# A change to a kernel

A Trainium2 kernel in raw Bass. Each change is traced through the code before it is run; then its result is given, and at the end why.

## The inputs

From the reference program:

~~~python
D_MODEL = 2048
BATCH = 1
SEQ = 256
DEPTH = 1
N_MEM = 256
EPS = 1e-6
DA_HEADS = 8
DA_QK_DIM = 64
DA_V_DIM = 2 * DA_QK_DIM
DA_ROT_DIM = DA_QK_DIM // 4
ROPE_THETA = 500000.0
Q_BLOCK = 128
RET_HEADS = 8
RET_QK_DIM = 64
RET_V_DIM = 128
RET_ROT_BASE = 10000.0
RET_CHUNK = 128
MEM_HEADS = 4
MEM_HEAD_DIM = 256
D_FF = 256 * (-(-(8 * D_MODEL) // (3 * 256)))
DA_Q_W = DA_HEADS * 2 * DA_QK_DIM
DA_K_W = DA_HEADS * 2 * DA_QK_DIM
DA_V_W = DA_HEADS * DA_V_DIM
RET_Q_W = RET_HEADS * RET_QK_DIM
RET_K_W = RET_HEADS * RET_QK_DIM
RET_V_W = RET_HEADS * RET_V_DIM
RET_G_W = RET_HEADS * RET_V_DIM
MEM_W = MEM_HEADS * MEM_HEAD_DIM
N_BRANCH = 3
GATE_W = N_BRANCH * D_MODEL
IN_SIZES = (DA_Q_W, DA_K_W, DA_V_W, RET_Q_W, RET_K_W, RET_V_W, RET_G_W, MEM_W, GATE_W)
IN_COLS = DA_Q_W + DA_K_W + DA_V_W + RET_Q_W + RET_K_W + RET_V_W + RET_G_W + MEM_W + GATE_W
kernel_name = 'hybrid_diffattn_retention_memxattn_swiglu'
_drawn_inputs = setup_inputs
def setup_inputs(seed: int = 0) -> dict:
    key = jax.random.key(seed)
    ks = jax.random.split(key, 32)
    f32 = jnp.float32
    def w(k, shape, fan_in):
        return jax.random.normal(k, shape, f32) * (fan_in ** -0.5)
    def gain(k, shape):
        return 1.0 + 0.02 * jax.random.normal(k, shape, f32)
    L, D = DEPTH, D_MODEL
    return {
        'x': jax.random.normal(ks[0], (BATCH, SEQ, D), f32),
        'mem': jax.random.normal(ks[1], (BATCH, N_MEM, D), f32),
        'positions': jnp.broadcast_to(jnp.arange(SEQ, dtype=jnp.int32)[None, :], (BATCH, SEQ)),
        'attn_norm_g': gain(ks[2], (L, D)),
        'w_in': w(ks[3], (L, D, IN_COLS), D),
        'da_q_norm_g': gain(ks[4], (L, DA_QK_DIM)),
        'da_k_norm_g': gain(ks[5], (L, DA_QK_DIM)),
        'da_lambda_q1': 0.1 * jax.random.normal(ks[6], (L, DA_QK_DIM), f32),
        'da_lambda_k1': 0.1 * jax.random.normal(ks[7], (L, DA_QK_DIM), f32),
        'da_lambda_q2': 0.1 * jax.random.normal(ks[8], (L, DA_QK_DIM), f32),
        'da_lambda_k2': 0.1 * jax.random.normal(ks[9], (L, DA_QK_DIM), f32),
        'da_subln_g': gain(ks[10], (L, DA_V_DIM)),
        'ret_norm_g': gain(ks[11], (L, RET_V_DIM)),
        'mem_norm_g': gain(ks[12], (L, D)),
        'w_mem_kv': w(ks[13], (L, D, 2 * MEM_W), D),
        'mem_q_norm_g': gain(ks[14], (L, MEM_HEAD_DIM)),
        'mem_k_norm_g': gain(ks[15], (L, MEM_HEAD_DIM)),
        'w_o_da': w(ks[16], (L, DA_V_W, D), DA_V_W),
        'w_o_ret': w(ks[17], (L, RET_V_W, D), RET_V_W),
        'w_o_mem': w(ks[18], (L, MEM_W, D), MEM_W),
        'w_out': w(ks[19], (L, D, D), D),
        'ffn_norm_g': gain(ks[20], (L, D)),
        'w_ffn_gate': w(ks[21], (L, D, D_FF), D),
        'w_ffn_up': w(ks[22], (L, D, D_FF), D),
        'w_ffn_down': w(ks[23], (L, D_FF, D), D_FF),
    }
def setup_inputs(seed=0):
    import zlib
    import numpy as np
    out = dict(_drawn_inputs(seed))
    spreads = {}
    factors = {'attn_norm_g': 2.802,
     'da_q_norm_g': 7.353,
     'da_k_norm_g': 6.263,
     'da_lambda_q1': 5.128,
     'da_lambda_k2': 8.0,
     'da_subln_g': 5.853,
     'ret_norm_g': 8.0,
     'mem_norm_g': 8.0,
     'mem_q_norm_g': 8.0,
     'mem_k_norm_g': 8.0,
     'ffn_norm_g': 4.287}
    for name, (base, spread) in spreads.items():
        noise = np.random.default_rng([zlib.crc32(name.encode()), seed]).standard_normal(out[name].shape)
        drawn = base * np.exp(spread * noise) if base else spread * noise
        out[name] = __import__('jax').numpy.asarray(drawn.astype(out[name].dtype))
    for name, factor in factors.items():
        out[name] = (out[name] * factor).astype(out[name].dtype)
    return out
~~~

## The kernel

This version passes the check below. Parts that the changes do not touch are left out, as marked.

~~~python
from contextlib import ExitStack
import numpy as np
import concourse.bass as bass
from concourse import mybir
F32 = mybir.dt.float32
F32R = mybir.dt.float32r
I32 = mybir.dt.int32
ALU = mybir.AluOpType
ACT = mybir.ActivationFunctionType
AX = mybir.AxisListType
P = 128
D = 2048
TB = 2
TOK = TB * P
NCOL = 512
KD = D // P
# ... lines 17 to 22 left out
D_FF = 5632
NF = D_FF // NCOL
DA_Q0, DA_K0, DA_V0 = 0, 1024, 2048
RT_Q0, RT_K0, RT_V0, RT_G0 = 3072, 3584, 4096, 5120
MQ0, GATE0 = 6144, 7168
# ... lines 28 to 36 stand in the diff
TWO_PI = (6.28125, 0.0019350051879882812, 3.019916050173085e-07)
ROUND = 12582912.0
def shape_constants():
    da = np.float32(DA_THETA) ** (-np.arange(DA_ROT // 2, dtype=np.float32) * np.float32(2.0) / np.float32(DA_ROT))
# ... lines 41 to 43 left out
def program(nc, x, mem, positions, w_in, da_q_norm_g, da_k_norm_g, da_lambda_q1, da_lambda_k1,
# ... lines 45 to 48 left out
    NROT = DA_ROT // 2 + RT_D // 2
    R1 = DA_ROT // 2
    with ExitStack() as ctx:
        def sb(name, shape, dt=F32):
# ... lines 53 to 70 stand in the diff
        g_cols = sb("g_cols", [P, 3 * KD])
        g_da = sb("g_da", [P, 2, DA_D])
        g_mem = sb("g_mem", [P, 2, MEM_D])
# ... lines 74 to 90 left out
        row_rstd = sb("row_rstd", [P, 3, TB])
        mx = sb("mx", [P, 4, 2])
        nmx = sb("nmx", [P, 4, 2])
# ... lines 94 to 99 stand in the diff
        pT = qn_flat[:, 0:768].rearrange("p (j c) -> p j c", j=2)
        osb = pm_flat[:, 0:512].rearrange("p (a c) -> p a c", a=2)
        ret_prod = pm_flat[:, 0:512].rearrange("p (n c) -> p n c", n=4)
# ... lines 103 to 105 left out
        tanh_g = qn[:, :, :, P:2 * P]
# ... lines 107 to 112 left out
        gt = proj[:, :, MQ0:MQ0 + NCOL]
        sg = proj[:, :, MQ0 + NCOL:MQ0 + 2 * NCOL]
        acc = [ctx.enter_context(nc.psum_tensor(f"acc{i}", [P, TB, NCOL], F32)) for i in range(2)]
        at = ctx.enter_context(nc.psum_tensor("at", [P, 4, 512], F32))
        loaded = [sem(f"loaded{i}") for i in range(RING)]
        hi_done, lo_done = sem("hi_done"), sem("lo_done")
        pair_used = sem("pair_used")
        acc_free = [sem(f"acc_free{i}") for i in range(2)]
        mem_in, x_in = [sem(f"mem_in{i}") for i in range(TB)], [sem(f"x_in{i}") for i in range(TB)]
        memT_in = [sem(f"memT_in{i}") for i in range(len(MEM_PIECES))]
        xT_in = [sem(f"xT_in{i}") for i in range(4)]
        x_again = sem("x_again")
        const_in = sem("const_in")
        gains_in = sem("gains_in")
        zeroed, masks = sem("zeroed"), sem("masks")
        row_sq, row_sum, row_mean, row_root = sem("row_sq"), sem("row_sum"), sem("row_mean"), sem("row_root")
        row_half = sem("row_half")
        col_ps, col_hi, col_lo = sem("col_ps"), sem("col_hi"), sem("col_lo")
        setup_v, setup_a = sem("setup_v"), sem("setup_a")
        end_done, end_added = sem("end_done"), sem("end_added")
        out_done = sem("out_done")
        def phase_sems(tag, names):
            return {n: sem(f"{tag}_{n}") for n in names}
        M = phase_sems("mem", "squared summed mean root normed values turned copied scored maxed negmax exped recip "
                              "weighed pT_ps pT ov hi lo".split())
        A = phase_sems("da", "squared summed mean root scaled gained rprod rot turned copied scored masked maxed "
                             "negmax exped recip lrecip second mixed pT_ps pT ov osq osum omean oroot onorm oT_ps "
                             "hi lo".split())
        R = phase_sems("ret", "decays tanh rprod rot turned copied scored weighed ov osq osum omean oroot onorm gmul "
# ... lines 142 to 147 stand in the diff
        w_in2, w_kv2, w_out2 = w_in[0], w_mem_kv[0], w_out[0]
        w_g2, w_u2, w_d2 = w_ffn_gate[0], w_ffn_up[0], w_ffn_down[0]
        @block.sync
        def _(sp):
            def load(w, row0, col0, g, s):
                if not (isinstance(g, int) and g < RING):
                    sp.wait_ge(lo_done, g - RING + 1)
                sp.dma_start(raw[:, s % RING], tiles(w, row0, col0)).then_inc(loaded[s % RING], 16)
            def load_chunk(w, row0, col0, g, s, n=KD // 2):
                for k in range(n):
                    load(w, row0 + 2 * P * k, col0, g + k, s + k)
            def const(dst, src, done):
                sp.dma_start(dst, src).then_inc(done, 16)
            def transposed(dst, src, k0, k1, done):
                sp.dma_start(dst[:, k0 // 8, k0 % 8:(k1 - 1) % 8 + 1, :],
                             src[k0 * P:k1 * P, :].rearrange("(k p) c -> p k c", p=P)).then_inc(done, 16)
            def mem_piece(n):
                transposed(memT, mem_t, *MEM_PIECES[n], memT_in[n])
            def rows(c0, src, t, done):
                sp.dma_start(proj[:, t, c0:c0 + D], src[0, t * P:(t + 1) * P, :]).then_inc(done[t], 16)
# ... lines 168 to 170 left out
            for g in range(1, 32):
# ... lines 172 to 177 left out
                if g in (21, 23, 24, 26):
                    n = (21, 23, 24, 26).index(g)
                    sp.wait_ge(row_sq, 2)
# ... lines 181 to 193 left out
            for gate, wo, g0 in ((GATE_MEM, w_o_mem, G_MB), (GATE_DA, w_o_da, G_DB), (GATE_RT, w_o_ret, G_RB)):
                with sp.Fori(1, 5) as n:
                    load_chunk(w_in2, 0, n * NCOL + (gate - NCOL), n * 12 + (g0 - 12), 0)
                    load_chunk(wo[0], 0, n * NCOL - NCOL, n * 12 + (g0 - 4), 8, 4)
                if gate == GATE_DA:
                    sp.wait_ge(A["lo"], 4)
                    for t in range(TB):
                        sp.dma_start(proj[:, t, 0:D], x[0, t * P:(t + 1) * P, :]).then_inc(x_again, 16)
            with sp.Fori(0, 4) as n:
# ... lines 203 to 222 stand in the diff
        def _(pool):
            nc.gpsimd.memset(ident[:], 0.0).then_inc(zeroed, 1)
            nc.gpsimd.memset(mask[:], 0.0).then_inc(zeroed, 1)
# ... lines 226 to 245 left out
            with pool.Fori(0, MEM_H) as i:
                head_roots(M["mean"], M["root"], i, 4)
            with pool.Fori(0, 4) as i:
                head_roots(A["mean"], A["root"], i, 16)
                head_roots(A["omean"], A["oroot"], i, 4)
# ... lines 251 to 256 stand in the diff
                act.wait_ge(loaded[s % RING],
                            (g // RING + 2) * 16 if isinstance(g, int) else g * 4 + (32 - 4 * (s % RING)))
                act.wait_ge(pair_used, g + 1)
                act.activation(w_hi[:, s % RING], raw[:, s % RING], ACT.Copy).then_inc(hi_done, 1)
            def row_squares(k, t, ready, c0):
                act.wait_ge(ready, 16)
                if k == 0:
                    act.wait_ge(col_lo, KD)
                else:
                    act.wait_ge(row_sq, t + 1)
                act.activation(proj[:, t, 2 * D:3 * D], proj[:, t, c0:c0 + D], ACT.Square,
                               accum_out=row_ss[:, k, t:t + 1]).then_inc(row_sq, 1)
            def high_input(norm, ks, dst, src):
                for k in ks:
                    act.activation(dst[:, k, :], src[:, k // 8, k % 8, :], ACT.Copy,
                                   scale=g_cols[:, norm * KD + k:norm * KD + k + 1]).then_inc(col_hi, 1)
            def high_columns(n0, ks, dst, scale, shift=0):
                for k in ks:
                    act.wait_ge(col_ps, n0 + k + 1 - 2 * KD)
                    act.activation(dst[:, (k + shift) % KD, :], at[:, k % 4, 0:TOK], ACT.Copy,
                                   scale=scale(k)).then_inc(col_hi, 1)
            def evacuate(g, p, norm, dst):
                act.wait_ge(pair_used, g + 1)
                for t in range(TB):
                    e = act.activation(dst[:, t], acc[p][:, t, :], ACT.Copy, scale=row_rstd[:, norm, t:t + 1])
                e.then_inc(acc_free[p], 1)
            act.wait_ge(zeroed, 4)
            act.activation(nmx[:, 0, 0:1], minus_half[:, 0:1], ACT.Copy)
            for s in range(RING):
                act.wait_ge(loaded[s], 16)
                act.activation(w_hi[:, s], raw[:, s], ACT.Copy).then_inc(hi_done, 1)
# ... lines 288 to 315 left out
            for s in range(16):
# ... lines 317 to 320 left out
                if s in (7, 15):
                    c0 = MQ0 + (s // 8) * NCOL
# ... lines 323 to 410 left out
            with act.Fori(0, 4) as i:
                for s in range(12):
                    if s == 0:
                        for j in range(2):
                            e = act.activation(dec[:, j, 0:256], rel[:], ACT.Exp,
                                               scale=sc[:, ds(i * 2 + (NROT + j), 1)])
                        e.then_inc(R["decays"], 1)
                        act.activation(tanh_g, proj[:, :, ds(i * 256 + RT_G0, 256)].rearrange(
                                           "p t (j d) -> p t j d", j=2), ACT.Tanh,
                                       scale=0.5).then_inc(R["tanh"], 1)
# ... lines 421 to 428 left out
                    if s == 10:
                        act.wait_ge(R["oT_ps"], i + 1)
                        act.activation(oT_hi[:, ds(i * 2, 2), :], at[:, 0, :].rearrange("p (a b) -> p a b", a=2),
                                       ACT.Copy).then_inc(R["hi"], 1)
# ... lines 433 to 443 left out
            def residual_squares(n):
                act.wait_ge(acc_free[n % 2], U_OUT + n // 2 + 2)
                act.wait_ge(row_sq, 4 + 2 * n)
                for t in range(TB):
                    act.activation(kvm[:, t, 0:NCOL], proj[:, t, n * NCOL:(n + 1) * NCOL], ACT.Square,
                                   accum_out=x2_ss[:, t, n:n + 1]).then_inc(row_sq, 1)
            def residual_columns(n):
                high_columns(3 * KD, range(4 * n, 4 * n + 4), hT_hi, lambda k: g_cols[:, 2 * KD + k:2 * KD + k + 1])
            for s in range(32):
                if s == 2:
                    high_columns(2 * KD, range(12, KD), oT_hi, lambda k: 0.5, 8)
                if s >= 8 and s % 8 == 1:
                    residual_squares(s // 8 - 1)
                if s >= 8 and s % 8 == 2:
# ... lines 458 to 496 stand in the diff
                ins.then_inc(s, 1)
                v.wait_ge(s, value)
            def low(g, s):
                v.wait_ge(hi_done, g + (RING + 1))
                v.tensor_tensor(w_lo[:, s % RING], raw[:, s % RING], w_hi[:, s % RING].bitcast(F32),
                                ALU.subtract).then_inc(lo_done, 1)
            def row_means(k):
                for t in range(TB):
                    v.wait_ge(row_sq, 2 * k + t + 1)
                    v.tensor_scalar(row_ms[:, k, t:t + 1], row_ss[:, k, t:t + 1], 1.0 / D, EPS, ALU.mult,
                                    ALU.add).then_inc(row_mean, 1)
            def low_columns(n0, ks, dst, hi, scale, shift=0):
                for k in ks:
                    v.wait_ge(col_hi, n0 + k + 1)
                    v.scalar_tensor_tensor(out=dst[:, (k + shift) % KD, :], in0=at[:, k % 4, 0:TOK], scalar=scale(k),
                                           in1=hi[:, (k + shift) % KD, :].bitcast(F32), op0=ALU.mult,
                                           op1=ALU.subtract).then_inc(col_lo, 1)
            def low_input(norm, ks, dst, hi, src):
                for k in ks:
                    v.wait_ge(col_hi, norm * KD + k + 1)
                    v.scalar_tensor_tensor(out=dst[:, k, :], in0=src[:, k // 8, k % 8, :],
                                           scalar=g_cols[:, norm * KD + k:norm * KD + k + 1],
                                           in1=hi[:, k, :].bitcast(F32), op0=ALU.mult,
                                           op1=ALU.subtract).then_inc(col_lo, 1)
            def mean_squares(src, n, width, i, X, summed, mean):
                step(v.tensor_reduce(ss[:, 0:n], src, AX.X, ALU.add), X[summed], i + 1)
                v.tensor_scalar(ms[:, 0:n], ss[:, 0:n], 1.0 / width, EPS, ALU.mult, ALU.add).then_inc(X[mean], 1)
            for p in range(2):
                v.nop().then_inc(acc_free[p], 1)
            for s in range(RING):
                v.wait_ge(hi_done, s + 1)
                v.tensor_tensor(w_lo[:, s], raw[:, s], w_hi[:, s].bitcast(F32), ALU.subtract).then_inc(lo_done, 1)
# ... lines 529 to 639 left out
            def gated(i, s, g0, u0, first, n0):
                if s == 11:
                    v.wait_ge(pair_used, i * 12 + (g0 + 12))
                    v.wait_ge(acc_free[0], i + (u0 + 2))
                    dst = kvm[:, :, ds(i * NCOL, NCOL)]
# ... lines 645 to 705 left out
            with v.Fori(0, 4) as i:
                for s in range(12):
                    if s == 0:
                        H = RT_D // 2
                        for t in range(TB):
# ... lines 711 to 716 left out
                            dst = qn[:, t, :, 0:128].rearrange("p k (j d) -> p k j d", j=2)
# ... lines 718 to 733 left out
                    if s == 7:
# ... lines 735 to 752 left out
                        v.tensor_tensor(o4, o4, tanh_g, ALU.mult).then_inc(R["gated"], 1)
                    if s == 10:
                        v.wait_ge(R["hi"], i + 1)
                        v.tensor_tensor(oT_lo[:, ds(i * 2, 2), :], at[:, 0, :].rearrange("p (a b) -> p a b", a=2),
                                        oT_hi[:, ds(i * 2, 2), :].bitcast(F32), ALU.subtract).then_inc(R["lo"], 1)
# ... lines 758 to 769 left out
            def residual(g, p, dst):
                v.wait_ge(pair_used, g + 1)
                v.tensor_tensor(dst, acc[p][:], dst, ALU.add).then_inc(acc_free[p], 1)
            v.wait_ge(x_again, 32)
            def residual_columns(n):
                low_columns(3 * KD, range(4 * n, 4 * n + 4), hT_lo, hT_hi,
                            lambda k: g_cols[:, 2 * KD + k:2 * KD + k + 1])
            for s in range(32):
                if s == 2:
                    low_columns(2 * KD, range(12, KD), oT_lo, oT_hi, lambda k: 0.5, 8)
                if s >= 8 and s % 8 == 2:
                    residual_columns(s // 8 - 1)
                if s % 8 == 7:
# ... lines 783 to 801 stand in the diff
                if s == 3:
                    v.wait_ge(row_sq, 4 + 8)
# ... lines 804 to 840 stand in the diff
                tok = slice(t * P, (t + 1) * P)
                for n, (a, w) in enumerate(((hi, w_hi), (hi, w_lo), (lo, w_hi))):
                    e = pe.matmul(acc[p][:, t, :], a[:, k0 + k, tok], w[:, s % RING, k, :],
                                  start=first and k == 0 and n == 0, stop=last and k == 1 and n == 2)
                return e
            def pair(g, s, hi, lo, k0, p, first, last, col=None):
                pe.wait_ge(lo_done, g + 1)
                if col is not None:
                    pe.wait_ge(col_lo, col)
# ... lines 850 to 853 left out
            def chunk_pair(g, s, hi, lo, k0, kk, nk, u, p, col=None):
                if kk == 0:
                    pe.wait_ge(acc_free[p], u + 1)
                e = pair(g, s, hi, lo, k0 + 2 * kk, p, kk == 0, kk == nk - 1, col)
                e.then_inc(pair_used, 1)
            def turn(out, src):
                return pe.transpose(out, src, ident[:])
            def turn_columns(n0, ks, src, c0):
                for k in ks:
                    pe.wait_ge(col_lo, n0 + k - 3)
# ... lines 864 to 998 left out
            for s in range(12):
# ... lines 1000 to 1002 left out
                if 1 <= s <= 4:
                    turn_columns(2 * KD, range(2 * s - 2, 2 * s), kvm, 0)
            turn_columns(2 * KD, range(8, 12), kvm, 0)
            for s in range(32):
                chunk_pair(G_OUT + s, s, oT_hi, oT_lo, 8 - 16 * (s % 8 > 3), s % 8, 8, U_OUT + s // 16, (s // 8) % 2,
                           2 * KD + 2 * s + 2 if s < 8 else None)
                if s == 1:
                    pe.wait_ge(merged, 8)
                    turn_columns(2 * KD, range(12, KD), kvm, 0)
                if s >= 8 and s % 8 == 0:
# ... lines 1013 to 1055 stand in the diff
        'mem_k_norm_g', 'w_o_da', 'w_o_ret', 'w_o_mem', 'w_out', 'w_ffn_gate', 'w_ffn_up', 'w_ffn_down']
def kernel(**inputs):
    import concourse.bacc as _bacc
# ... lines 1059 to 1075 left out
~~~

## The check

Each version is built for the chip and then run in the instruction-level simulator with its race detector on. The run must end, and the outputs must be finite and agree with the reference within bounds. A version can fail by a data race, a semaphore race, a deadlock, NaN or inf, wrong values, a read of memory that it has not written, or a refusal by the build. The simulator fills memory that was never written with NaN and refuses most reads of bytes that still belong to an earlier tile.

## Change 1, to the kernel above

~~~diff
--- before.py
+++ after.py
@@ -28,9 +28,14 @@
 GATE_DA, GATE_RT, GATE_MEM = GATE0, GATE0 + D, GATE0 + 2 * D
 RING = 4
 G_KV, G_MQ, G_PROJ, G_MB, G_DB, G_RB, G_OUT, G_F0, G_F = 0, 32, 48, 144, 192, 240, 288, 320, 336
-G_END = G_F + 24 * (NF - 1)
 U_KV, U_MQ, U_PROJ, U_MB, U_DB, U_RB, U_OUT, U_F0, U_F = 0, 2, 3, 9, 13, 17, 21, 23, 24
-U_END = U_F + 3 * (NF - 1)
+S, N = True, False
+GU = (N, S, N, S, S, N, S, N)
+KPAIR = (4, 0, 5, 1, 2, 6, 3, 7)
+UNIT_PART = (0, 1, 3, 4, 6, 8, 9, 11, 12, 13, 14, 15)
+PARTS, UNITS, SLOTS, RAWS, NS = 16, 12, 4, 3, 4
+ALIGN = 8
+N0, S0W, S0T, N1, S1W, S1T, S2W, S2T, N2, S3W, S3T, N3, D0, D1, D2, D3 = range(PARTS)
 MEM_PIECES = ((0, 2), (2, 4), (4, 8), (8, 12), (12, 16))
 NEG = -1.0e30
 FAR = 3.0e7
@@ -53,18 +58,6 @@
             return ctx.enter_context(nc.sbuf_tensor(name, shape, dt))
         def sem(name):
             return ctx.enter_context(nc.semaphore(name))
-        raw = sb("raw", [P, RING, 2, NCOL])
-        w_hi = sb("w_hi", [P, RING, 2, NCOL], F32R)
-        w_lo = sb("w_lo", [P, RING, 2, NCOL], F32R)
-        hT_hi = sb("hT_hi", [P, KD, TOK], F32R)
-        hT_lo = sb("hT_lo", [P, KD, TOK], F32R)
-        oT_hi = sb("oT_hi", [P, KD, TOK], F32R)
-        oT_lo = sb("oT_lo", [P, KD, TOK], F32R)
-        proj = sb("proj", [P, TB, GATE0])
-        kvm = sb("kvm", [P, TB, D])
-        sq = sb("sq", [P, TB, 2, 256])
-        qn = sb("qn", [P, TB, 2, 256])
-        pm = sb("pm", [P, 4, 384])
         ident = sb("ident", [P, P])
         mask = sb("mask", [P, P])
         rel = sb("rel", [P, 256])
@@ -94,6 +87,46 @@
         den = sb("den", [P, 4, 2])
         rden = sb("rden", [P, 4, 2])
         lrden = sb("lrden", [P, 2, 2])
+        sb("align", [P, ALIGN])
+        hT_hi = sb("hT_hi", [P, KD, TOK], F32R)
+        hT_lo = sb("hT_lo", [P, KD, TOK], F32R)
+        with ExitStack() as mixers:
+            def mixer(name, shape, dt=F32):
+                return mixers.enter_context(nc.sbuf_tensor(name, shape, dt))
+            raw = mixer("raw", [P, RING, 2, NCOL])
+            w_hi = mixer("w_hi", [P, RING, 2, NCOL], F32R)
+            w_lo = mixer("w_lo", [P, RING, 2, NCOL], F32R)
+            oT_hi = mixer("oT_hi", [P, KD, TOK], F32R)
+            oT_lo = mixer("oT_lo", [P, KD, TOK], F32R)
+            kvm = mixer("kvm", [P, TB, D])
+            proj = mixer("proj", [P, TB, GATE0])
+            sq = mixer("sq", [P, TB, 2, 256])
+            qn = mixer("qn", [P, TB, 2, 256])
+            pm = mixer("pm", [P, 4, 384])
+        def block4(name, dt=F32):
+            return sb(name, [P, 4, NCOL], dt)
+        aT_hi = sb("aT_hi", [P, 4, TOK], F32R)
+        aT_lo = sb("aT_lo", [P, 4, TOK], F32R)
+        down = [sb(f"down{n}", [P, TB, NCOL]) for n in range(2)]
+        f_hi2, f_hi3 = block4("f_hi2", F32R), block4("f_hi3", F32R)
+        f_lo2, f_lo3 = block4("f_lo2", F32R), block4("f_lo3", F32R)
+        f_hi0, f_hi1 = block4("f_hi0", F32R), block4("f_hi1", F32R)
+        f_lo0, f_lo1 = block4("f_lo0", F32R), block4("f_lo1", F32R)
+        f_raw0, f_raw1 = block4("f_raw0"), block4("f_raw1")
+        sb("rows_t0", [P, D])
+        f_raw2 = block4("f_raw2")
+        sum0 = block4("sum0")
+        sb("act_t0", [P, 2 * NCOL])
+        sb("rows_t1", [P, D])
+        sum1 = block4("sum1")
+        cmb_hi = sb("cmb_hi", [P, NS, 4, P], F32R)
+        sb("act_t1", [P, 2 * NCOL])
+        cmb_lo = sb("cmb_lo", [P, NS, 4, P], F32R)
+        u2 = sb("u2", [P, NCOL])
+        f_hi = (f_hi0, f_hi1, f_hi2, f_hi3)
+        f_lo = (f_lo0, f_lo1, f_lo2, f_lo3)
+        f_raw = (f_raw0, f_raw1, f_raw2)
+        sums = (sum0, sum1)
         sq_flat, qn_flat, pm_flat = (a[:].rearrange(r) for a, r in (
             (sq, "p t k d -> p (t k d)"), (qn, "p t k d -> p (t k d)"), (pm, "p b c -> p (b c)")))
         qkT = sq_flat.rearrange("p (j c) -> p j c", j=2)
@@ -142,6 +175,14 @@
                               "gated oT_ps hi lo".split())
         merged = sem("merged")
         ff_ps, ff_hi, ff_lo = sem("ff_ps"), sem("ff_hi"), sem("ff_lo")
+        f_loaded = [sem(f"f_loaded{n}") for n in range(RAWS)]
+        part_hi, part_lo, part_done = sem("part_hi"), sem("part_lo"), sem("part_done")
+        sum_a, sum_b, sum_done = sem("sum_a"), sem("sum_b"), sem("sum_done")
+        cmb_f, cmb_split = sem("cmb_f"), sem("cmb_split")
+        p1_out, u2_made, u3_made, u_done = sem("p1_out"), sem("u2_made"), sem("u3_made"), sem("u_done")
+        gate_sum, up_sum, silu_done, gated_up = sem("gate_sum"), sem("up_sum"), sem("silu_done"), sem("gated_up")
+        up_scaled = sem("up_scaled")
+        down_out, down_added = sem("down_out"), [sem(f"down_added{n}") for n in range(2)]
         block = ctx.enter_context(nc.Block())
         def tiles(w, row0, col0):
             return w[ds(row0, 2 * P), ds(col0, NCOL)].rearrange("(k p) n -> p k n", p=P)
@@ -203,20 +244,38 @@
                 load_chunk(w_out2, 0, n * NCOL, n * 8 + G_OUT, 0)
             load_chunk(w_g2, 0, 0, G_F0, 0)
             load_chunk(w_u2, 0, 0, G_F0 + 8, 8)
-            with sp.Fori(1, NF) as f:
-                g0 = f * 24 + (G_F - 24)
-                load_chunk(w_g2, 0, f * NCOL, g0, 0)
-                load_chunk(w_u2, 0, f * NCOL, g0 + 8, 8)
-                for n in range(4):
-                    load_chunk(w_d2, f * NCOL - NCOL, n * NCOL, g0 + (16 + 2 * n), 2 * n, 2)
+            sp.wait_ge(row_sq, 4 + 8)
+            def quad(f, u, first):
+                r, col = u % RAWS, f * NCOL
+                top = [f * NCOL + (k * P - NCOL) for k in (0, 2)]
+                if not (first and u < RAWS):
+                    sp.wait_ge(part_lo, f * PARTS + (UNIT_PART[u - RAWS] + 1 - PARTS - (PARTS if u < RAWS else 0)))
+                if u < 8:
+                    q = KPAIR[u]
+                    sp.dma_start(f_raw[r][:, 1:3], tiles(w_g2, 2 * P * q, col)).then_inc(f_loaded[r], 16)
+                    sp.dma_start(f_raw[r][:, 0:4:3], tiles(w_u2, 2 * P * q, col)).then_inc(f_loaded[r], 16)
+                else:
+                    for k in range(2):
+                        sp.dma_start(f_raw[r][:, 2 * k:2 * k + 2], tiles(w_d2, top[k], (u - 8) * NCOL)
+                                     ).then_inc(f_loaded[r], 16)
+            for u in range(UNITS):
+                quad(1, u, True)
+            with sp.Fori(2, NF) as f:
+                sp.compute_val(f * NCOL * 4)
+                for u in range(UNITS):
+                    quad(f, u, False)
             for n in range(4):
-                load_chunk(w_d2, (NF - 1) * NCOL, n * NCOL, G_END + 2 * n, 2 * n, 2)
+                r = n % RAWS
+                sp.wait_ge(part_lo, (NF - 1) * PARTS + (UNIT_PART[UNITS - RAWS + n] + 1 - PARTS if n < RAWS else 1))
+                for k in range(0, 4, 2):
+                    sp.dma_start(f_raw[r][:, k:k + 2], tiles(w_d2, (NF - 1) * NCOL + k * P, n * NCOL)
+                                 ).then_inc(f_loaded[r], 16)
             for n in range(3):
-                sp.wait_ge(acc_free[n % 2], U_END + n // 2 + 2)
+                sp.wait_ge(end_added, n + 1)
                 sp.dma_start(out[0].rearrange("(t p) n -> p t n", p=P)[:, :, n * NCOL:(n + 1) * NCOL],
                              proj[:, :, n * NCOL:(n + 1) * NCOL]).then_inc(out_done, 16)
             for t in range(TB):
-                sp.wait_ge(end_added, t + 1)
+                sp.wait_ge(end_added, 4 + t)
                 sp.dma_start(out[0, t * P:(t + 1) * P, D - NCOL:D], proj[:, t, D - NCOL:D]).then_inc(out_done, 16)
             sp.wait_ge(out_done, 16 * 5)
         @block.gpsimd
@@ -251,6 +310,10 @@
             with pool.Fori(0, 4) as i:
                 head_roots(R["omean"], R["oroot"], i, 4)
             row_roots(2)
+            for n in range(4 * (NF - 1)):
+                pool.wait_ge(down_out, n + 1)
+                pool.dma_start(proj[:, :, (n % 4) * NCOL:(n % 4 + 1) * NCOL], down[n % 2][:],
+                               accum_op=ALU.add).then_inc(down_added[n % 2], 16)
         @block.scalar
         def _(act):
             def high(g, s):
@@ -458,39 +521,90 @@
                     residual_columns(s // 8 - 1)
                 high(G_OUT + s, s)
             residual_squares(3)
-            def silu(g, u, f):
+            def silu(g):
                 act.wait_ge(pair_used, g + 1)
-                if f is not None:
-                    act.wait_ge(acc_free[1], u + 1)
                 for t in range(TB):
                     e = act.activation(sg[:, t], acc[0][:, t, :], ACT.Silu, scale=row_rstd[:, 2, t:t + 1])
                 e.then_inc(acc_free[0], 1)
-            def high_acts(f, dst):
+            def high_acts(f, dst, src):
                 act.wait_ge(ff_ps, f)
-                act.activation(dst[:, 0:4, :], at[:, 0:2, :].rearrange("p b (a c) -> p (b a) c", a=2),
-                               ACT.Copy).then_inc(ff_hi, 1)
+                act.activation(dst[:, 0:4, :], src.rearrange("p b (a c) -> p (b a) c", a=2), ACT.Copy).then_inc(ff_hi, 1)
             for s in range(16):
                 if s == 2:
                     residual_columns(3)
                 if s == 8:
                     act.wait_ge(row_root, 6)
-                    silu(G_F0 + 7, U_F0, None)
-                high(G_F0 + s, s)
-            def feed_forward(f, s):
-                if s == 3:
-                    high_acts(f, oT_hi)
-                if s == 8:
-                    silu(f * 24 + (G_F - 24 + 7), f * 3 + (U_F - 3), f)
-                high(f * 24 + (G_F - 24 + s), s)
-            with act.Fori(1, NF - 1) as f:
-                for s in range(24):
-                    feed_forward(f, s)
-            for s in range(24):
-                if s == 19:
-                    high_acts(NF, hT_hi)
-                feed_forward(NF - 1, s)
-            for s in range(4):
-                high(G_END + s, s)
+                    silu(G_F0 + 7)
+                if s == 11:
+                    act.wait_ge(cmb_f, 5)
+                    act.activation(cmb_hi[:], sums[1][:].rearrange("p q (c m) -> p q c m", c=4),
+                                   ACT.Copy).then_inc(cmb_split, 1)
+                if s < 12:
+                    high(G_F0 + s, s)
+            def turn_free(f, p):
+                if isinstance(f, int) and f == 1 and p < SLOTS:
+                    act.wait_ge(pair_used, G_F0 + (16 if p >= 2 else 0))
+                else:
+                    act.wait_ge(part_done, f * PARTS + (p + 1 - SLOTS - PARTS))
+            def quad_loaded(f, u):
+                act.wait_ge(f_loaded[u % RAWS], f * (32 * UNITS // RAWS) + 32 * (u // RAWS + 1 - UNITS // RAWS))
+            def high_whole(f, p, u):
+                quad_loaded(f, u)
+                turn_free(f, p)
+                act.activation(f_hi[p % SLOTS][:], f_raw[u % RAWS][:], ACT.Copy).then_inc(part_hi, 1)
+            def high_three(f, p, u):
+                quad_loaded(f, u)
+                turn_free(f, p)
+                act.activation(f_hi[p % SLOTS][:, 0:3], f_raw[u % RAWS][:, 1:4], ACT.Copy).then_inc(part_hi, 1)
+            def high_sums(f, p, i):
+                act.wait_ge(sum_done, f * NS + (i + 1 - NS))
+                turn_free(f, p)
+                act.activation(f_hi[p % SLOTS][:], sums[i % 2][:], ACT.Copy).then_inc(part_hi, 1)
+            def down_copy(f, n):
+                act.wait_ge(part_done, f * PARTS + (D0 + n + 1 - PARTS))
+                if not isinstance(f, int) or f > 1 or n > 1:
+                    act.wait_ge(down_added[n % 2], f * 32 + (16 * (n // 2) - 32))
+                act.activation(down[n % 2][:], at[:, 2 * (n % 2):2 * (n % 2) + 2, :], ACT.Copy).then_inc(down_out, 1)
+            def feed_forward(f, first):
+                def down_before(n):
+                    if not first:
+                        down_copy(f - 1, n)
+                down_before(0)
+                high_whole(f, N0, 0)
+                down_before(1)
+                high_three(f, S0W, 1)
+                down_before(2)
+                high_sums(f, S0T, 0)
+                down_before(3)
+                high_acts(f, aT_hi, at[:, 0:2, :])
+                high_whole(f, N1, 2)
+                high_three(f, S1W, 3)
+                high_sums(f, S1T, 1)
+                high_three(f, S2W, 4)
+                high_sums(f, S2T, 2)
+                high_whole(f, N2, 5)
+                high_three(f, S3W, 6)
+                high_sums(f, S3T, 3)
+                high_whole(f, N3, 7)
+                high_whole(f, D0, 8)
+                act.wait_ge(part_done, f * PARTS + (S3W + 1 - PARTS))
+                act.activation(sg[:, 0], at[:, 0, :], ACT.Copy).then_inc(p1_out, 1)
+                high_whole(f, D1, 9)
+                high_whole(f, D2, 10)
+                high_whole(f, D3, 11)
+                act.wait_ge(gate_sum, f)
+                for t in range(TB):
+                    e = act.activation(sg[:, t], sg[:, t], ACT.Silu, scale=row_rstd[:, 2, t:t + 1])
+                e.then_inc(silu_done, 1)
+            feed_forward(1, True)
+            feed_forward(2, False)
+            with act.Fori(3, NF) as f:
+                feed_forward(f, False)
+            for n in range(4):
+                down_copy(NF - 1, n)
+                if n == 1:
+                    high_acts(NF, hT_hi, acc[0][:])
+                high_whole(NF, n, n)
         @block.vector
         def _(v):
             def step(ins, s, value):
@@ -783,19 +897,31 @@
                     n = s // 8
                     residual(G_OUT + s, n % 2, proj[:, :, n * NCOL:(n + 1) * NCOL])
                 low(G_OUT + s, s)
-            def activations(g, u, f):
+            def activations(g, u):
                 v.wait_ge(pair_used, g + 1)
                 v.wait_ge(acc_free[0], u + 2)
-                if f is not None:
-                    v.wait_ge(ff_ps, f)
                 for t in range(TB):
                     e = v.scalar_tensor_tensor(out=gt[:, t], in0=acc[1][:, t, :], scalar=row_rstd[:, 2, t:t + 1],
                                                in1=sg[:, t], op0=ALU.mult, op1=ALU.mult)
                 e.then_inc(acc_free[1], 1)
-            def low_acts(f, dst, hi):
+            def low_acts(f, dst, hi, src):
                 v.wait_ge(ff_hi, f)
-                v.tensor_tensor(dst[:, 0:4, :], at[:, 0:2, :].rearrange("p b (a c) -> p (b a) c", a=2),
+                v.tensor_tensor(dst[:, 0:4, :], src.rearrange("p b (a c) -> p (b a) c", a=2),
                                 hi[:, 0:4, :].bitcast(F32), ALU.subtract).then_inc(ff_lo, 1)
+            whole = sums[0][:].rearrange("p b (k c) -> p (b k) c", c=TOK)
+            pairs = sums[0][:].rearrange("p q (k c) -> p q k c", k=2)
+            mixed = sums[1][:].rearrange("p q (c m) -> p q c m", c=4)
+            def combine():
+                v.wait_ge(col_lo, 4 * KD)
+                step(v.tensor_tensor(whole, hT_hi[:, 0:2 * NS, :].bitcast(F32), hT_lo[:, 0:2 * NS, :].bitcast(F32),
+                                     ALU.add), cmb_f, 1)
+                a11, a12 = pairs[:, :, 0, 0:P], pairs[:, :, 1, 0:P]
+                a21, a22 = pairs[:, :, 0, P:2 * P], pairs[:, :, 1, P:2 * P]
+                v.tensor_tensor(mixed[:, :, 3], a11, a21, ALU.subtract).then_inc(cmb_f, 1)
+                step(v.tensor_tensor(mixed[:, :, 0], a22, a21, ALU.subtract), cmb_f, 3)
+                step(v.scalar_tensor_tensor(out=mixed[:, :, 1], in0=mixed[:, :, 0], scalar=-1.0, in1=a11, op0=ALU.mult,
+                                            op1=ALU.subtract), cmb_f, 4)
+                v.tensor_tensor(mixed[:, :, 2], a12, mixed[:, :, 1], ALU.add).then_inc(cmb_f, 1)
             for s in range(16):
                 if s == 2:
                     residual_columns(3)
@@ -804,37 +930,103 @@
                     step(v.tensor_reduce(row_ss[:, 2, :], x2_ss[:], AX.X, ALU.add), row_sum, 1)
                     v.tensor_scalar(row_ms[:, 2, :], row_ss[:, 2, :], 1.0 / D, EPS, ALU.mult,
                                     ALU.add).then_inc(row_mean, 1)
-                if s == 15:
+                if s == 9:
+                    combine()
+                if s == 12:
+                    v.wait_ge(cmb_split, 1)
+                    v.tensor_tensor(cmb_lo[:], mixed, cmb_hi[:].bitcast(F32), ALU.subtract).then_inc(cmb_split, 1)
+                if s < 12:
+                    low(G_F0 + s, s)
+            def low_whole(f, p, u):
+                v.wait_ge(part_hi, f * PARTS + (p + 1 - PARTS))
+                v.tensor_tensor(f_lo[p % SLOTS][:], f_raw[u % RAWS][:], f_hi[p % SLOTS][:].bitcast(F32),
+                                ALU.subtract).then_inc(part_lo, 1)
+            def low_three(f, p, u):
+                v.wait_ge(part_hi, f * PARTS + (p + 1 - PARTS))
+                v.tensor_tensor(f_lo[p % SLOTS][:, 0:3], f_raw[u % RAWS][:, 1:4], f_hi[p % SLOTS][:, 0:3].bitcast(F32),
+                                ALU.subtract).then_inc(part_lo, 1)
+            def low_sums(f, p, i):
+                v.wait_ge(part_hi, f * PARTS + (p + 1 - PARTS))
+                v.tensor_tensor(f_lo[p % SLOTS][:], sums[i % 2][:], f_hi[p % SLOTS][:].bitcast(F32),
+                                ALU.subtract).then_inc(part_lo, 1)
+            def sum_first(f, i, u):
+                r, t = f_raw[u % RAWS], sums[i % 2]
+                v.wait_ge(f_loaded[u % RAWS], f * (32 * UNITS // RAWS) + 32 * (u // RAWS + 1 - UNITS // RAWS))
+                v.tensor_tensor(t[:, 0:2], r[:, 1:4:2], r[:, 0:1].to_broadcast([P, 2, NCOL]),
+                                ALU.add).then_inc(sum_a, 1)
+            def sum_rest(f, i, u):
+                r, t, n = f_raw[u % RAWS], sums[i % 2], f * NS + (i + 1 - NS)
+                v.wait_ge(sum_a, n)
+                step(v.tensor_tensor(t[:, 2], t[:, 0], r[:, 3], ALU.add), sum_b, n)
+                v.tensor_tensor(t[:, 3], t[:, 2], r[:, 2], ALU.add).then_inc(sum_done, 1)
+            def products_out(f):
+                v.wait_ge(p1_out, f)
+                v.wait_ge(part_done, f * PARTS + (S3T + 1 - PARTS))
+                step(v.tensor_tensor(u2[:], at[:, 1, :], sg[:, 0], ALU.add), u2_made, f)
+                v.tensor_tensor(gt[:, 0], at[:, 2, :], u2[:], ALU.add)
+                step(v.tensor_tensor(sg[:, 1], at[:, 3, :], u2[:], ALU.add), u3_made, f)
+                v.tensor_tensor(gt[:, 1], at[:, 2, :], sg[:, 1], ALU.add).then_inc(u_done, 1)
+            def gate_and_up(f):
+                v.wait_ge(part_done, f * PARTS + (N3 + 1 - PARTS))
+                v.wait_ge(u_done, f)
+                v.tensor_tensor(sg, acc[0][:], sg, ALU.add).then_inc(gate_sum, 1)
+                v.tensor_tensor(gt, acc[1][:], gt, ALU.subtract).then_inc(up_sum, 1)
+            def multiply(f):
+                v.wait_ge(up_sum, f)
+                v.wait_ge(silu_done, f)
+                for t in range(TB):
+                    e = v.scalar_tensor_tensor(out=gt[:, t], in0=gt[:, t], scalar=row_rstd[:, 2, t:t + 1],
+                                               in1=sg[:, t], op0=ALU.mult, op1=ALU.mult)
+                e.then_inc(gated_up, 1)
+            def feed_forward(f, first):
+                sum_first(f, 0, 1)
+                low_whole(f, N0, 0)
+                sum_rest(f, 0, 1)
+                low_three(f, S0W, 1)
+                if first:
                     v.wait_ge(row_root, 6)
-                    activations(G_F0 + s, U_F0, None)
-                low(G_F0 + s, s)
-            def feed_forward(f, s):
-                if s == 3:
-                    low_acts(f, oT_lo, oT_hi)
-                if s == 15:
-                    activations(f * 24 + (G_F - 24 + s), f * 3 + (U_F - 3), f)
-                if s in (17, 19, 21, 23):
-                    n = (s - 17) // 2
-                    residual(f * 24 + (G_F - 24 + s), n % 2, proj[:, :, n * NCOL:(n + 1) * NCOL])
-                low(f * 24 + (G_F - 24 + s), s)
-            with v.Fori(1, NF - 1) as f:
-                for s in range(24):
-                    feed_forward(f, s)
-            for s in range(24):
-                if s == 19:
-                    low_acts(NF, hT_lo, hT_hi)
-                feed_forward(NF - 1, s)
-            for s in range(8):
-                if s == 7:
-                    for t in range(TB):
-                        v.wait_ge(end_done, t + 1)
-                        v.tensor_tensor(proj[:, t, D - NCOL:D], acc[1][:, t, :], proj[:, t, D - NCOL:D],
-                                        ALU.add).then_inc(end_added, 1)
-                elif s % 2 == 1:
-                    n = s // 2
-                    residual(G_END + s, n % 2, proj[:, :, n * NCOL:(n + 1) * NCOL])
-                if s < 4:
-                    low(G_END + s, s)
+                    activations(G_F0 + 15, U_F0)
+                low_sums(f, S0T, 0)
+                sum_first(f, 1, 3)
+                low_acts(f, aT_lo, aT_hi, at[:, 0:2, :])
+                low_whole(f, N1, 2)
+                sum_rest(f, 1, 3)
+                low_three(f, S1W, 3)
+                sum_first(f, 2, 4)
+                low_sums(f, S1T, 1)
+                sum_rest(f, 2, 4)
+                low_three(f, S2W, 4)
+                sum_first(f, 3, 6)
+                low_sums(f, S2T, 2)
+                low_whole(f, N2, 5)
+                sum_rest(f, 3, 6)
+                low_three(f, S3W, 6)
+                low_sums(f, S3T, 3)
+                low_whole(f, N3, 7)
+                low_whole(f, D0, 8)
+                low_whole(f, D1, 9)
+                products_out(f)
+                low_whole(f, D2, 10)
+                gate_and_up(f)
+                low_whole(f, D3, 11)
+                multiply(f)
+            feed_forward(1, True)
+            with v.Fori(2, NF) as f:
+                feed_forward(f, False)
+            for n in range(4):
+                if n == 2:
+                    low_acts(NF, hT_lo, hT_hi, acc[0][:])
+                low_whole(NF, n, n)
+            for n in range(3):
+                rows = proj[:, :, n * NCOL:(n + 1) * NCOL]
+                v.wait_ge(part_done, (NF - 1) * PARTS + n + 1)
+                v.wait_ge(down_added[n % 2], 32 * (NF - 1) - 16 * (n < 2))
+                v.tensor_tensor(rows, at[:, 2 * (n % 2):2 * (n % 2) + 2, :], rows, ALU.add).then_inc(end_added, 1)
+            v.wait_ge(down_added[1], 32 * (NF - 1))
+            for t in range(TB):
+                rows = proj[:, t, D - NCOL:D]
+                v.wait_ge(end_done, t + 1)
+                v.tensor_tensor(rows, at[:, 2 + t, :], rows, ALU.add).then_inc(end_added, 1)
         @block.tensor
         def _(pe):
             def three_passes(s, hi, lo, k0, p, k, t, first, last):
@@ -1013,43 +1205,106 @@
                     n = s // 8 - 1
                     pe.wait_ge(acc_free[n % 2], U_OUT + n // 2 + 2)
                     turn_columns(3 * KD, range(4 * n, 4 * n + 4), proj, 0)
-            def turn_acts(drained):
-                pe.wait_ge(acc_free[1], drained)
+            def turn_acts(dst):
                 for k in range(4):
                     for t in range(TB):
                         c0 = (k % 2) * 256 + t * P
-                        e = turn(at[:, k // 2, c0:c0 + P], gt[:, t, k * P:(k + 1) * P])
+                        e = turn(dst[:, k // 2, c0:c0 + P], gt[:, t, k * P:(k + 1) * P])
                 e.then_inc(ff_ps, 1)
             for s in range(16):
                 chunk_pair(G_F0 + s, s, hT_hi, hT_lo, 0, s % 8, 8, U_F0, s // 8, 3 * KD + 2 * s + 2 if s < 8 else None)
                 if s == 1:
                     pe.wait_ge(acc_free[1], U_F0 + 1)
                     turn_columns(3 * KD, range(12, KD), proj, 0)
-            def feed_forward(f, s):
-                g, u = f * 24 + (G_F - 24 + s), f * 3 + (U_F - 3)
-                if s < 16:
-                    chunk_pair(g, s, hT_hi, hT_lo, 0, s % 8, 8, u, s // 8)
+            def split_ready(f, p):
+                pe.wait_ge(part_lo, f * PARTS + (p + 1 - PARTS))
+            def product(dst, hi, lo, p, b, first, last):
+                whi, wlo = f_hi[p % SLOTS], f_lo[p % SLOTS]
+                pe.matmul(dst, hi, whi[:, b, :], start=first, stop=False)
+                pe.matmul(dst, hi, wlo[:, b, :], start=False, stop=False)
+                return pe.matmul(dst, lo, whi[:, b, :], start=False, stop=last)
+            def block_a(t, k):
+                return hT_hi[:, k, t * P:(t + 1) * P], hT_lo[:, k, t * P:(t + 1) * P]
+            def combined(i, c):
+                return cmb_hi[:, i, c, :], cmb_lo[:, i, c, :]
+            def plain(f, p, q, first, last):
+                split_ready(f, p)
+                for k in range(2):
+                    for n, b in enumerate((1 + k, 3 * k)):
+                        for t in range(TB):
+                            e = product(acc[n][:, t, :], *block_a(t, 2 * q + k), p, b, first and k == 0, last and k == 1)
+                e.then_inc(part_done, 1)
+            def fast_weights(f, p, i):
+                split_ready(f, p)
+                product(at[:, 0, :], *block_a(0, 2 * i), p, 0, i == 0, i == NS - 1)
+                product(acc[0][:, 0, :], *block_a(0, 2 * i + 1), p, 1, False, False)
+                product(acc[1][:, 0, :], *combined(i, 2), p, 2, False, False).then_inc(part_done, 1)
+            def fast_sums(f, p, i):
+                split_ready(f, p)
+                product(at[:, 2, :], *combined(i, 0), p, 0, i == 0, i == NS - 1)
+                product(at[:, 3, :], *combined(i, 3), p, 1, i == 0, i == NS - 1)
+                product(at[:, 1, :], *combined(i, 1), p, 2, i == 0, i == NS - 1)
+                product(acc[0][:, 1, :], *block_a(1, 2 * i + 1), p, 3, False, False).then_inc(part_done, 1)
+            def down_chunk(f, p, n, hi, lo):
+                split_ready(f, p)
+                for k in range(4):
+                    for t in range(TB):
+                        e = product(at[:, 2 * (n % 2) + t, :], hi[:, k, t * P:(t + 1) * P],
+                                    lo[:, k, t * P:(t + 1) * P], p, k, k == 0, k == 3)
+                e.then_inc(part_done, 1)
+            def feed_forward(f, first):
+                if first:
+                    pe.wait_ge(acc_free[0], U_F0 + 2)
+                    pe.wait_ge(acc_free[1], U_F0 + 2)
                 else:
-                    if s == 16:
-                        pe.wait_ge(ff_lo, f)
-                    n = (s - 16) // 2
-                    chunk_pair(g, s, oT_hi, oT_lo, 0, s % 2, 2, u + (1 + n // 2), n % 2)
-                if s == 2:
-                    turn_acts(f * 3 + (U_F - 2))
-            with pe.Fori(1, NF - 1) as f:
-                for s in range(24):
-                    feed_forward(f, s)
-            for s in range(24):
-                feed_forward(NF - 1, s)
-                if s == 17:
-                    turn_acts(U_END - 1)
+                    pe.wait_ge(gated_up, f - 1)
+                    pe.wait_ge(down_out, f * 4 - 5)
+                turn_acts(at)
+                plain(f, N0, KPAIR[0], True, False)
+                pe.wait_ge(ff_lo, f)
+                if first:
+                    pe.wait_ge(cmb_split, 2)
+                else:
+                    pe.wait_ge(down_out, f * 4 - 4)
+                fast_weights(f, S0W, 0)
+                fast_sums(f, S0T, 0)
+                plain(f, N1, KPAIR[2], False, False)
+                fast_weights(f, S1W, 1)
+                fast_sums(f, S1T, 1)
+                fast_weights(f, S2W, 2)
+                fast_sums(f, S2T, 2)
+                plain(f, N2, KPAIR[5], False, False)
+                fast_weights(f, S3W, 3)
+                fast_sums(f, S3T, 3)
+                plain(f, N3, KPAIR[7], False, True)
+                pe.wait_ge(u_done, f)
+                down_chunk(f, D0, 0, aT_hi, aT_lo)
+                down_chunk(f, D1, 1, aT_hi, aT_lo)
+                if not first:
+                    if isinstance(f, int):
+                        pe.wait_ge(gated_up, f)
+                        turn_acts(acc[0])
+                pe.wait_ge(down_out, f * 4 - 3)
+                down_chunk(f, D2, 2, aT_hi, aT_lo)
+                pe.wait_ge(down_out, f * 4 - 2)
+                down_chunk(f, D3, 3, aT_hi, aT_lo)
+            feed_forward(1, True)
+            with pe.Fori(2, NF - 1) as f:
+                feed_forward(f, False)
+            feed_forward(NF - 1, False)
             pe.wait_ge(ff_lo, NF)
-            for s in range(7):
-                chunk_pair(G_END + s, s, hT_hi, hT_lo, 0, s % 2, 2, U_END + s // 4, (s // 2) % 2)
-            pe.wait_ge(lo_done, G_END + 8)
+            for n in range(3):
+                if n < 2:
+                    pe.wait_ge(down_out, 4 * (NF - 1) - 1 + n)
+                else:
+                    pe.wait_ge(end_added, 1)
+                down_chunk(NF, n, n, hT_hi, hT_lo)
+            pe.wait_ge(end_added, 2)
+            split_ready(NF, 3)
             for t in range(TB):
-                for k in range(2):
-                    e = three_passes(7, hT_hi, hT_lo, 2, 1, k, t, False, True)
+                for k in range(4):
+                    e = product(at[:, 2 + t, :], hT_hi[:, k, t * P:(t + 1) * P], hT_lo[:, k, t * P:(t + 1) * P], 3, k,
+                                k == 0, k == 3)
                 e.then_inc(end_done, 1)
 _INS = ['x', 'mem', 'positions', 'w_in', 'da_q_norm_g', 'da_k_norm_g', 'da_lambda_q1', 'da_lambda_k1',
         'da_lambda_q2', 'da_lambda_k2', 'da_subln_g', 'ret_norm_g', 'w_mem_kv', 'mem_q_norm_g',
~~~

### Trace

1. Hunks in order.
   - Constants: G_END and U_END go. PARTS=16, UNITS=12, SLOTS=4, RAWS=3, NS=4, KPAIR and UNIT_PART come.
   - SBUF: the mixer buffers move into an inner stack, and feed-forward buffers are laid over them.
   - Semaphores: about two dozen are added.
   - SP: `quad` loads, and new output waits.
   - Pool: 40 accumulating DMAs `down` -> `proj`.
   - ACT and DVE: splits, weight sums, product recombination, down copies.
   - PE: `plain`, `fast_weights`, `fast_sums`, `down_chunk`, using `acc` and the four `at` banks.

2. Do the overlays spare live rows? Bytes are per partition from the start of `raw`.
   - Old: raw 0, w_hi 16384, w_lo 32768, oT_hi 49152, oT_lo 65536, kvm 81920, proj 98304 (28672 per t), sq 155648, qn 159744, pm 163840, end 169984.
   - New: aT 0-8192, down to 16384, f_hi2/3 to 32768, f_lo2/3 to 49152, f_hi0/1 to 65536, f_lo0/1 to 81920, f_raw0/1 to 98304.
   - Then rows_t0 98304-106496, exactly proj[:,0,0:D]. f_raw2 ends at 114688 and sum0 at 122880. act_t0 122880-126976 is MQ0 (24576 B in) plus 4096.
   - rows_t1 126976-135168, sum1 to 143360, cmb_hi to 151552, act_t1 to 155648, cmb_lo to 163840, u2 to 165888.
   - Residual rows, `gt` and `sg` keep their bytes. Apart from padding, the peak grows only by `align`, 32 bytes.

3. Are the old tenants gone at first write?
   - f_raw lies on kvm and old proj columns. SP waits `row_sq, 4 + 8`, reached by residual_squares(3), the last kvm writer, itself behind the last OUT residual.
   - Slots 0 and 1 lie on oT; `turn_free` waits pair_used 320, the end of OUT. Slots 2 and 3 lie on w_hi/w_lo and wait 336, the end of F0.
   - aT and down lie on raw and come behind ff_ps 1, after all F0 pairs.
   - `high` primes chunk g+4, so `s < 12` still splits chunks 4 to 15.

4. Is the algebra right? Quads hold b12 (up k0), b11 (gate k0), b21 (gate k1), b22 (up k1).
   - Sums: t0=b11+b12, t1=b22+b12, t2=t0+b22, t3=t2+b21.
   - Combined A: m0=a22-a21, m1=a21-a22-a11, m2=a12+m1, m3=a11-a21.
   - Winograd's form with b12, b21, a12 and a22 negated gives P1=a11b11, P5=m0t0, P6=m1t2, P7=m3t1, and it negates both up outputs.
   - Gate t0 = P1+a12b21. Gate t1 = P1+P6+P7+a22t3. Up t0 = m2b22-(P1+P6+P5). Up t1 = -(P1+P6+P7+P5).
   - The code forms u2=at1+sg0, gt0=at2+u2, sg1=at3+u2, gt1=at2+sg1, then `acc[0]+sg` and `acc[1]-gt`. All four agree. KPAIR units 0, 2, 5, 7 give pairs 4 to 7 and the rest give 0 to 3.

5. Combine counts: cmb_f reaches 1, 2, 3, 4, 5, and each dependent DVE read follows a `step`. ACT waits 5. DVE waits cmb_split 1 before the low half, and PE waits 2. sum1 is rewritten by DVE only later in its own queue, after ACT's read is signalled.

6. Raw ring.
   - Loads add 32 per unit and 128 per f per slot. For f=1,u=0 the wait is 128-96=32. For NF=11,n=0 it is 1312=1280+32, and n=3 gives 1344.
   - Reload of u waits for the low part of u-3. `sum_rest` also reads raw, but each one precedes its `low_three` on DVE, so that part_lo covers it.
   - For f=2,u=0 the wait is 32+13+1-32=14, D1 of f=1. At the end, n=3 waits 161, the low of the first final part.

7. Split slots: ACT waits part_done of p-4. Final p=0 waits 176+1-4-16=157, D0 of f=10. DVE follows by part_hi. Sums buffers: `sum_first(2)` follows `low_sums(0)`, and `sum_first(3)` follows `low_sums(1)`. Each low waits part_hi, so ACT's read is also over.

8. PSUM banks at f.
   - turn_acts overwrites at 0 and 1 after down_out 4f-5, the third copy of f-1. For f=2 that is 3.
   - fast_weights waits ff_lo f, then 4f-4, so all four banks are free.
   - ACT copies at0 after S3W while PE writes at1-3. products_out waits p1_out and S3T while N3 writes only acc.
   - D0 waits u_done, D2 waits 4f-3 and D3 waits 4f-2. acc is refilled only after gated_up.
   - No bank has two engines at once. Each DVE instruction takes one PSUM tensor. Accumulations start once per bank and continue without start.

9. Could the queues cycle?
   - f=1: DVE runs sum_rest before its low parts. activations needs only F0 pairs and silu. PE's turn_acts then supplies ACT's high_acts.
   - At the end of f=1, PE may stall before D2 for down_out 1. ACT first finishes D3 and silu, which need gate_sum from DVE after low D2 and not from PE's D2, then copies D0. No cycle.
   - Middle f: ACT copies D0, then D1, which releases D2 and D3 before it waits for them.

10. Accumulating DMAs: do two additions to one column block overlap? DMA n+4 needs copy n+4, which waits for every earlier DMA of that parity. Check f=1,n=2: wait 16; f=2,n=0: wait 32. So one DMA per semaphore is in flight, which also meets the Trainium skill's rule in "DMA: Bandwidth & Descriptors" that accumulation needs the earlier completion and issue from GpSimd. Only full counts of 16 are waited on.

11. Tail.
   - turn_acts(acc[0]) follows gated_up 10 and is ff_ps 11. hT is overwritten after its last N3 read, since the PE page says matmuls complete in order.
   - PE reuses banks after down_out 39 and 40, then end_added 1 and 2.
   - DVE waits part_done 161 to 163 and down_added 304, 304, 320, then 320. Each parity totals 20*16=320.
   - end_added runs 1 to 5, and SP waits 1, 2, 3, 4, 5. The last two tiles sit in banks 2 and 3, each behind its own end_done.

12. Shapes: raw `0:4:3` selects blocks 0 and 3, and `1:4:2` selects 1 and 3. Matmul outputs are 128x512, one bank. `compute_val` and `to_broadcast` have no printed definition, so nothing is concluded from them. Hi/lo products keep near-fp32 accuracy, and the sums lose only a few roundings.

13. Weighing: no fault is found. The riskiest access is the accumulating DMA into `proj`, closed by `act.wait_ge(down_added[n % 2], ...)` before each copy but the first two and the final waits of 304 and 320. The forecast is a pass, with residual doubt about builder calls.

Verdict before the run: it passes the check (chance of passing: 83 in 100).

### Result

The version passed the check. It also gave the right result on a Trainium2 chip.

## Why change 1 passed

A near version deadlocked:

~~~text
DeadlockException: Deadlock detected!
simulate(): machine quiescent with 44 timeline(s) still parked — deadlock:
  core 0 I-2412: parked on SemWait { wait: SyncWait { sync_type: semaphore, id: 100, ant_name: Some("loaded0"), wait_mode: sem_ge_imm, wait_value: Some(1360), wait_reg: None }, receive_overhead_ns: 4 }
  core 0 I-3720: parked on SemWait { wait: SyncWait { sync_type: semaphore, id: 104, ant_name: Some("hi_done"), wait_mode: sem_ge_imm, wait_value: Some(337), wait_reg: None }, receive_overhead_ns: 7 }
[cut]
~~~

From that version to this one (the hunks that bear on the fault; 8 others are left out):

~~~diff
--- before.py
+++ after.py
@@ -539,9 +536,10 @@
                     act.wait_ge(row_root, 6)
                     silu(G_F0 + 7)
-                if s == 12:
+                if s == 11:
                     act.wait_ge(cmb_f, 5)
                     act.activation(cmb_hi[:], sums[1][:].rearrange("p q (c m) -> p q c m", c=4),
                                    ACT.Copy).then_inc(cmb_split, 1)
-                high(G_F0 + s, s)
+                if s < 12:
+                    high(G_F0 + s, s)
             def turn_free(f, p):
                 if isinstance(f, int) and f == 1 and p < SLOTS:
@@ -931,13 +931,11 @@
                     v.tensor_scalar(row_ms[:, 2, :], row_ss[:, 2, :], 1.0 / D, EPS, ALU.mult,
                                     ALU.add).then_inc(row_mean, 1)
-                if s == 10:
+                if s == 9:
                     combine()
-                if s == 14:
+                if s == 12:
                     v.wait_ge(cmb_split, 1)
                     v.tensor_tensor(cmb_lo[:], mixed, cmb_hi[:].bitcast(F32), ALU.subtract).then_inc(cmb_split, 1)
-                if s == 15:
-                    v.wait_ge(row_root, 6)
-                    activations(G_F0 + s, U_F0)
-                low(G_F0 + s, s)
+                if s < 12:
+                    low(G_F0 + s, s)
             def low_whole(f, p, u):
                 v.wait_ge(part_hi, f * PARTS + (p + 1 - PARTS))
~~~

The change ends the old weight ring at chunk 335: SP's last `load_chunk` is `load_chunk(w_u2, 0, 0, G_F0 + 8, 8)`. But `high` and `low` prime the chunk four ahead, so the last four trips of the F0 loop would ask for chunks 336 to 339. The guards `if s < 12:` before `high(G_F0 + s, s)` and before `low(G_F0 + s, s)` keep it right.

The near version has neither guard. At s = 12, g = 332 and `(g // RING + 2) * 16` is 1360, the value I-2412 is parked on for `loaded0`. With 336 chunks over four slots, each slot receives 84 increments of 16, so 1344 is the ceiling. On DVE `g + (RING + 1)` is 337, where I-3720 is parked on `hi_done`; ACT can reach only 336. The other timelines are likely downstream; the message is cut.

With the guards, the last trip is g = 331: it waits for 1344, and `low` brings `lo_done` to 336, exactly what PE's last F0 pair needs (`g + 1` with g = 335).

The rule is semaphore arithmetic from the code, confirmed by the message: a wait above the total of all increments never passes. Whether the near version's other differing lines matter is not run.

The trace in hindsight. The forecast was right. Step 3 decided it: "`high` primes chunk g+4, so `s < 12` still splits chunks 4 to 15" is true, recounted as chunks 324 to 335. It did not go on to say that without the guard ACT waits for 1360 against 1344, and step 9's search for cycles passes over this ring end. Step 13 named the accumulating DMA as the riskiest access instead. Rechecked: overlay bytes, the product algebra, 157, 161, 1312, 1344, 304, 320, and 40 DMAs. Step 12 left `compute_val` and `to_broadcast` open; the simulator pass and the right result on the chip settle that both are accepted here.

To carry over. When a change cuts off the tail of a prefetching ring, total the producer's increments per slot and compare them with the highest wait of every consumer that runs ahead. Then check that the last consumer still gets its full count.
